# A change to a kernel

A Trainium2 kernel in raw Bass. Each change is traced through the code before it is run; then its result is given, and at the end why.

## The inputs

From the reference program:

~~~python
D_MODEL = 1024
BATCH = 1
SEQ = 128
DEPTH = 2
DEC_BATCH = 1
DEC_SEQ = 128
PAST_LEN = 128
GRID_W = 64
MA_HEADS = 4
MA_DK = 128
MA_DV = 128
MA_CHUNK = 64
NA_HEADS = 8
NA_DH = 64
NA_KR_MAX = 8
NA_KC = 16
NA_QB = 16
NA_KB = NA_QB + NA_KC
CTX_QBLOCK = 128
HG_HEADS = 4
HG_DK = 128
HG_DV = 128
HG_CHUNK = 32
BRANCH_W = 512
MA_W = MA_HEADS * MA_DK
NA_W = NA_HEADS * NA_DH
HG_W = HG_HEADS * HG_DK
N_GROUPS = 4
EXP_PER_GROUP = 4
N_EXPERTS = N_GROUPS * EXP_PER_GROUP
TOP_K_INNER = 2
D_EXPERT = 512
ROPE_BASE = 10000.0
LN_EPS = 1e-5
RMS_EPS = 1e-6
DEEPNORM_ALPHA = (2 * DEPTH) ** 0.25
DEEPNORM_BETA = (8 * DEPTH) ** -0.25
IN_SIZES = (MA_W, MA_W, MA_HEADS * MA_DV, MA_HEADS * MA_DV,
            MA_HEADS, MA_HEADS, MA_HEADS, MA_HEADS,
            NA_W, NA_W, NA_W,
            HG_W, HG_W, HG_W, HG_HEADS * HG_DV, HG_HEADS * HG_DV,
            D_MODEL, D_MODEL, D_MODEL)
N_IN = sum(IN_SIZES)
kernel_name = "hybrid_mlstm_natten_hgrn2_hmoe_diffusion_step"
~~~

The reference program's inputs, by name, type and shape:

~~~text
x_prompt: float32 [1, 128, 1024]
x_sample: float32 [1, 128, 1024]
c: float32 [1, 1024]
cache_na_k: float32 [1, 2, 8, 128, 64]
cache_na_v: float32 [1, 2, 8, 128, 64]
state_mlstm_C: float32 [1, 2, 2, 4, 128, 128]
state_mlstm_n: float32 [1, 2, 2, 4, 128]
state_mlstm_m: float32 [1, 2, 2, 4]
state_hgrn: float32 [1, 2, 2, 4, 128, 128]
c_ctx: float32 [1024]
w_mod: float32 [2, 1024, 6144]
b_mod: float32 [2, 6144]
w_in: float32 [2, 1024, 9232]
b_in: float32 [2, 9232]
mlstm_fbias: float32 [2, 2, 4]
hgrn_lb_logits: float32 [2, 2, 512]
na_rpb: float32 [2, 8, 15, 31]
w_branch: float32 [2, 3, 512, 1024]
w_out: float32 [2, 1024, 1024]
ln_g: float32 [2, 2, 1024]
ln_b: float32 [2, 2, 1024]
w_rg: float32 [2, 1024, 4]
w_re: float32 [2, 1024, 16]
w_e1: float32 [2, 16, 1024, 512]
w_e3: float32 [2, 16, 1024, 512]
w_e2: float32 [2, 16, 512, 1024]
~~~

## The kernel

This version passes the check below. Parts that the changes do not touch are left out, as marked.

~~~python
from contextlib import ExitStack
import numpy as np
import concourse.bass as bass
# ... lines 4 to 9 stand in the diff
P = 128
D = 1024
DEPTH = 2
G = 2
KT = D // P
W = 512
# ... lines 16 to 18 left out
BT = W // P
NE = 16
FE = 512
# ... lines 22 to 25 left out
ALPHA = (2 * DEPTH) ** 0.25
QSCALE = DK ** -0.5
NSCALE = NAD ** -0.5
RING = 3
SLOT = KT * W
# ... lines 31 to 36 stand in the diff
GATES_COL = 2048
GATE_BUF = [CF_F, CF_B, CQ, CI, AQ, AK]
LEVELS = [64, 32, 16, 8, 4, 2, 1]
NL = len(LEVELS)
MOD_COLS = {0: 0, 1: 4, 2: 8, 3: 12, 6: 16, 7: 20, 8: 24, 9: 28}
MOD_ROWS = {4: 0, 5: 1, 10: 2, 11: 3}
SHIFT, SCALE = (0, 16), (8, 24)
def fields(sizes):
    at, out = 0, {}
    for name, n in sizes:
        out[name] = (at, n)
        at += n
# ... lines 49 to 55 stand in the diff
                         ("b_rows", W), ("past", DEPTH)])
H_ROUNDS = []
for _g in range(G):
    H_ROUNDS += [("prep", _g, 0), ("turn", _g, 0)] + [("level", _g, i) for i in range(NL + 1)] + [("out", _g, 0)]
# ... lines 60 to 90 left out
def build(nc, dram, out):
    ctx = ExitStack()
    with ctx:
        def sb(name, shape, dt=F32):
            return ctx.enter_context(nc.sbuf_tensor(name, shape, dt))
        def sem(name):
# ... lines 97 to 102 stand in the diff
        hT = sb("hT", [P, KT, G * P])
        ch = sb("ch", [P, G, 12, W])
        lb = sb("lb", [P, 2, W])
        scT = sb("scT", [P, KT, G])
        scZ = sb("scZ", [P, KT, 4, 8])
        mod = sb("mod", [P, 32, G])
        grow = sb("grow", [8, W])
        hbuf = sb("hbuf", [P, 13 * W])
        o_norm = sb("o_norm", [P, G, W])
        tbuf = sb("tbuf", [P, 8 * W])
# ... lines 113 to 126 left out
        brT = tbuf[:, 0:4 * W].rearrange("p (b k t) -> p b k t", b=2, k=BT)
        em = tbuf[:, 0:2 * W].rearrange("p (d n) -> p d n", d=2)
        dg = tbuf[:, 2 * W:4 * W].rearrange("p (d n) -> p d n", d=2)
        am = tbuf[:, 4 * W:5 * W]
        qTa = tbuf[:, 5 * W:6 * W]
        kTa = tbuf[:, 6 * W:7 * W]
        hs = tbuf[:, 7 * W:8 * W]
# ... lines 134 to 144 stand in the diff
            a = small_at[0]
            small_at[0] += n
            v = sm[:, a:a + n]
            if len(shape) == 2:
# ... lines 149 to 174 left out
        r_mx, r_p, r_m1, r_m2, r_e, r_w = (small(G) for _ in range(6))
        r_pre = small(G)
        r_sel, r_o1, r_o2, r_le, r_eq, r_in = (small(G, 4) for _ in range(6))
        r_x = small(G, 4, 4)
# ... lines 179 to 184 stand in the diff
            return ap.rearrange("p (h n) -> p h n", h=HEADS)
        def over_heads(ap):
            return ap.unsqueeze(1).to_broadcast([P, HEADS, P])
        def over_cols(ap, n=P):
            return ap.unsqueeze(2).to_broadcast([P, 4, n])
        def c_(name):
            a, n = CONST[name]
            return const[:, a:a + n]
# ... lines 193 to 195 left out
        ident, ones = c_("ident"), c_("ones")
        level_mask = c_("level_mask").bitcast(U8).rearrange("p (d i n) -> p d i n", d=2, i=NL)
        tri = [c_("tri_f"), c_("tri_b")]
        rest = [c_("rest_f"), c_("rest_b")]
# ... lines 200 to 211 left out
        slot_loaded = [sem(f"slot_loaded{i}") for i in range(RING)]
        bias_loaded = [sem(f"bias_loaded{i}") for i in range(RING)]
        slot_used = sem("slot_used")
# ... lines 215 to 244 left out
        grep_filled = sem("grep_filled")
        grep_ready = sem("grep_ready")
        ln_var = sem("ln_var")
        ln_rstd = sem("ln_rstd")
# ... lines 249 to 265 stand in the diff
        y_stored = sem("y_stored")
        N_STATE = 4 * 16
        class Chain:
            def __init__(self, eng, s, per, index=0):
                self.eng, self.s, self.per, self.index, self.n = eng, s, per, index, 0
            def __call__(self, ins, alone=None):
                self.n += 1
                ins.then_inc(self.s, 1)
                self.eng.wait_ge(self.s, self.index * self.per + self.n)
                if alone is not None:
                    self.eng.sem_inc(alone, 1)
            def close(self):
                assert self.n <= self.per, (self.s, self.n)
                if self.n < self.per:
                    self.eng.sem_inc(self.s, self.per - self.n)
# ... lines 281 to 289 stand in the diff
        def half(l, n, i=0):
            return l * halves + (half_before[n] + i + 1)
        def in_order(h_round, t_round, q):
            for n in range(NH):
# ... lines 294 to 298 left out
        T_CHUNK = {(kind, g): c for g in range(G) for kind, c in (("turn", AK), ("read_f", AV), ("na_turn", BK), ("na_out", BV))}
        block = ctx.enter_context(nc.Block())
        @block.sync
        def _(sp):
# ... lines 303 to 309 stand in the diff
                sp.dma_start(lb_e, dram["lb_logits"]).then_inc(ldata_loaded, 16)
                sp.dma_start(ldata[:, :], dram["ldata"][l]).then_inc(ldata_loaded, 16)
                for i in range(N_MOD):
                    load(l, i, i % RING)
                for c in range(N_IN):
                    load(l, N_MOD + c, c % RING)
                    sp.wait_ge(proj_read, l * (2 * N_IN) + (2 * c + 2))
                    sp.dma_start(bias_ring[:, c % RING, :], dram["b_in"][l * N_IN + c]).then_inc(bias_loaded[c % RING], 16)
                for i in range(N_MOD + N_IN, FIRST_EXPERT_SLOT):
                    load(l, i, i % RING)
                    if i == N_MOD + N_IN:
                        sp.wait_ge(h_dve, l * NH + NH)
                        sp.wait_ge(h_act, l * NH + NH)
                        sp.wait_ge(h_pool, l * NH + NH)
                        sp.wait_ge(state_stored, l * N_STATE + N_STATE)
# ... lines 325 to 335 stand in the diff
            sp.wait_ge(y_stored, 16 * G)
            sp.wait_ge(kv_stored, 32 * DEPTH)
            sp.wait_ge(state_stored, N_STATE * DEPTH)
            sp.wait_ge(hgrn_stored, 16 * DEPTH)
# ... lines 340 to 347 stand in the diff
                pe.wait_ge(slot_loaded[i % RING], arrived(l, i))
                return ring[:, i % RING, :].rearrange("p (k n) -> p k n", k=KT)
            def turn(b, src):
                for j in range(4):
                    mm = pe.transpose(psum[:, b, j * P:(j + 1) * P], src[:, j * P:(j + 1) * P], ident)
                return mm
            def turn_x(l, sub):
                pe.wait_ge(x_ready, l * 2 + (sub + 1))
                for g in range(G):
                    for b in range(2):
                        turn(2 * g + b, x[:, g, b * W:(b + 1) * W]).then_inc(xt_filled, 1)
                pe.wait_ge(xt_read, l * 8 + (4 * sub + 4))
            def gate_row(l, sub, half_, g):
# ... lines 361 to 368 stand in the diff
            with pe.Fori(0, DEPTH) as l:
                pe.wait_ge(ldata_loaded, l * 32 + 32)
                def h_round(n):
                    kind, g, i = H_ROUNDS[n]
# ... lines 373 to 376 left out
                    if kind in ("prep", "gate"):
                        pe.sem_inc(h_pe, 1)
                    if kind == "turn":
                        turn(EX, ch[:, g, CQ, :])
                        turn(EX + 1, ch[:, g, CF_F, :])
                        turn(PP, ch[:, g, CF_B, :]).then_inc(h_pe, 1)
# ... lines 383 to 504 left out
                for q in range(QUARTERS):
# ... lines 506 to 512 left out
                    if part:
                        mm.then_inc(slot_used if g else proj_filled, 1)
# ... lines 515 to 517 left out
                for b, src in enumerate((AO, BQ, CG)):
# ... lines 519 to 528 left out
                    for g in range(G):
                        for hf in range(2):
                            if b:
                                pe.wait_ge(br_added, l * 12 + (4 * (b - 1) + 2 * g + hf + 1))
# ... lines 533 to 535 left out
                            mm.then_inc(slot_used if (g, hf) == (1, 1) else br_filled, 1)
                for g in range(G):
                    for b in range(2):
                        pe.wait_ge(br_added, l * 12 + (8 + 2 * g + b + 1))
                        turn(4 + 2 * g + b, y[:, g, b * W:(b + 1) * W]).then_inc(yt_filled, 1)
                pe.wait_ge(yt_ready, l * 4 + 4)
                for hf in range(2):
                    w = slot(l, N_MOD + N_IN + N_BR + hf)
                    for g in range(G):
# ... lines 545 to 547 left out
                        for k in range(KT):
                            mm = pe.matmul(bank(2 * hf + g), hT[:, k, g * P:(g + 1) * P], w[:, k, :],
                                           start=(k == 0), stop=(k == KT - 1))
                        mm.then_inc(slot_used if g else out_filled, 1 + hf * g)
                turn_x(l, 1)
                for g in range(G):
                    for k in range(KT):
# ... lines 555 to 594 stand in the diff
            act.activation(mod[:, 0:KT, :], scT[:, :, :], ACT.Exp, scale=-1.0).then_inc(exp_c, 1)
            with act.Fori(0, DEPTH) as l:
                link = Chain(act, act_chain, 16, l)
                act.wait_ge(lb_max, l + 1)
                act.activation(lb_e, lb_e, ACT.Exp).then_inc(lb_exp, 1)
                def h_round(n):
# ... lines 601 to 608 left out
                    elif kind == "turn":
                        act.activation(k_T[:, 0, :], bank(EX + 1), ACT.Copy)
                        act.activation(k_T[:, 1, :], bank(PP), ACT.Copy).then_inc(h_act, 1)
                    elif kind == "level":
                        act.activation(decay, bank(EX, 2), ACT.Exp).then_inc(h_act, 1)
                    elif kind == "out":
# ... lines 615 to 622 left out
                        act.activation(h4b, h4b, ACT.Exp, scale=-0.5).then_inc(h_act, 1)
                    elif kind == "gate":
                        act.wait_ge(proj_read, proj(l, CG, g))
                        act.activation(hbuf[:, 0:W], ch[:, g, CG, :], ACT.Exp, scale=-1.0).then_inc(h_act, 1)
                def t_round(n):
                    kind, g, i = T_ROUNDS[n]
                    act.wait_ge(t_pe, l * NT + (n + 1))
                    if kind == "forget":
                        act.wait_ge(t_half, half(l, n, 0))
                        act.activation(fn, fn, ACT.Exp).then_inc(t_back, 1)
                        act.wait_ge(t_half, half(l, n, 1))
                        act.activation(fn, fn, ACT.Ln).then_inc(t_act, 1)
                    elif kind == "decay":
# ... lines 636 to 644 left out
                        act.activation(ex[:, :, g, :], mt[:, :, g, :], ACT.Exp, scale=-1.0).then_inc(t_act, 1)
# ... lines 646 to 652 left out
                    elif kind == "norm_state":
# ... lines 654 to 659 left out
                        act.sem_inc(t_act, 1)
                    elif kind == "gate":
                        act.wait_ge(proj_read, proj(l, AO, g))
                        act.activation(am, ch[:, g, AO, :], ACT.Exp, scale=-1.0).then_inc(t_act, 1)
                    elif kind == "na_turn":
                        act.activation(na_qT, bank(T), ACT.Copy, scale=NSCALE).then_inc(t_act, 1)
                    elif kind == "na_scores":
                        act.wait_ge(t_half, half(l, n))
                        act.activation(tbuf[:, 0:(1 + g) * W], tbuf[:, 0:(1 + g) * W], ACT.Exp).then_inc(t_act, 1)
                    elif kind == "na_probs" and g == 1:
                        act.activation(na_pT[:, 1, :], bank(T + 1), ACT.Copy).then_inc(t_act, 1)
                    else:
                        act.sem_inc(t_act, 1)
                for q in range(QUARTERS):
# ... lines 674 to 680 left out
                    if q % 2 and c >= 12:
                        act.wait_ge(proj_read, proj(l, c, g))
                        act.wait_ge(sig_done, l * 12 + ((c - 12) * 2 + g + 1))
                        act.activation(sig, ch[:, g, GATE_BUF[c - 12], :], ACT.Exp, scale=-1.0).then_inc(sig_exp, 1)
                act.wait_ge(kv_stored, l * 32 + 32)
                for b in range(3):
                    act.wait_ge(br_turned, l * 3 + (b + 1))
                    if b == 2:
                        act.wait_ge(slot_used, used(l, N_MOD + N_IN))
                    act.activation(tbuf[:, (b % 2) * 1024:(b % 2) * 1024 + 1024].rearrange("p (b n) -> p b n", b=2),
                                   bank(T, 2), ACT.Copy).then_inc(br_ready, 1)
                for g in range(G):
                    for b in range(2):
                        act.wait_ge(yt_filled, l * 4 + (2 * g + b + 1))
                        act.activation(hT[:, 4 * b:4 * b + 4, g * P:(g + 1) * P],
                                       bank(4 + 2 * g + b).rearrange("p (k n) -> p k n", k=4), ACT.Copy).then_inc(yt_ready, 1)
                def finish(sub):
                    for n in range(4 * sub, 4 * sub + 4):
                        act.wait_ge(grep_filled, l * 8 + (n + 1))
                        act.wait_ge(out_added, l * 8 + (n + 1))
                        act.activation(grep, bank(4 + n % 2), ACT.Copy).then_inc(grep_ready, 1)
                    for g in range(G):
                        act.wait_ge(ln_var, l * 4 + (2 * sub + g + 1))
# ... lines 704 to 724 stand in the diff
        def _(dve):
            tt, ts, stt = dve.tensor_tensor, dve.tensor_scalar, dve.scalar_tensor_tensor
            dve.sem_inc(ldata_free, 1)
            dve.sem_inc(x_ready, 1)
# ... lines 729 to 736 stand in the diff
            ts(mod[:, 0:KT, :], mod[:, 0:KT, :], 1.0, None, ALU.add).then_inc(dve_tick, 1)
            dve.wait_ge(dve_tick, 2)
            dve.reciprocal(mod[:, 0:KT, :], mod[:, 0:KT, :]).then_inc(dve_tick, 1)
            dve.wait_ge(dve_tick, 3)
            tt(scT[:, :, :], scT[:, :, :], mod[:, 0:KT, :], ALU.mult).then_inc(dve_tick, 1)
            dve.wait_ge(dve_tick, 4)
            for j in range(4):
                ins = dve.tensor_copy(scZ[:, :, j, 2 * j:2 * j + 2], scT[:, :, :])
            ins.then_inc(silu_c, 1)
            with dve.Fori(0, DEPTH) as l:
# ... lines 747 to 750 left out
                for j in range(DEPTH):
                    ins = tt(lb_e[:, :, j, :], lb_e[:, :, j, :], lb_m, ALU.subtract)
                ins.then_inc(lb_max, 1)
# ... lines 754 to 758 left out
                dve.wait_ge(slot_used, used(l, N_MOD - 1))
# ... lines 760 to 764 left out
                def modulate(sub):
                    for n in range(4):
                        dve.wait_ge(xt_filled, l * 8 + (4 * sub + n + 1))
                        g, b = n // 2, n % 2
                        for j in range(4):
                            k = 4 * b + j
                            ins = ts(hT[:, k, g * P:(g + 1) * P], psum[:, n, j * P:(j + 1) * P],
                                     mod[:, SCALE[sub] + k, g:g + 1], mod[:, SHIFT[sub] + k, g:g + 1], ALU.mult, ALU.add)
                        ins.then_inc(xt_read, 1)
                modulate(0)
                def h_round(n):
                    kind, g, i = H_ROUNDS[n]
                    dve.wait_ge(h_pe, l * NH + (n + 1))
                    if kind == "prep":
                        dve.wait_ge(h_exp, l * G + (g + 1))
                        link(ts(hsig, hsig, 1.0, None, ALU.add))
                        dve.reciprocal(hsig, hsig).then_inc(h_sigmoid, 1)
# ... lines 782 to 812 left out
                def t_round(n):
# ... lines 814 to 830 left out
                    elif kind == "cumsum":
                        flat = [v.rearrange("p d g h -> p (d g h)") for v in (bc, ig)]
# ... lines 833 to 839 left out
                    elif kind == "decay":
                        for d in range(2):
                            ins = tt(heads(em[:, d, :]), over_heads(mask[1 - d]), heads(bank(T + d)), ALU.subtract)
                            if g == 0:
                                last = (P - 1) * (1 - d)
                                ins = tt(ws[:, d, :], ig[:, d, g, :], heads(bank(T + d))[:, :, last], ALU.subtract)
# ... lines 846 to 850 left out
                    elif kind == "scores":
                        for d in range(2):
                            ins = tt(em[:, d, :], em[:, d, :], bank(T), ALU.mult)
                        ins.then_inc(t_dve, 1)
                    elif kind == "read_f":
                        den = psum[:, T + 1, 0:8].rearrange("p (d h) -> p d h", d=2)
# ... lines 857 to 869 left out
                    elif kind in ("read_b", "inter_b"):
                        terms = [(T, rr[:, 1, :])] + [(T + 1, wi[:, 0, 1, :])] * g if kind == "read_b" else [(T, wi[:, 1, 1, :])]
                        for j, (b, s) in enumerate(terms):
                            link(tt(heads(am), heads(bank(b)), over_cols(s), ALU.mult))
                            ins = tt(hs, hs, am, ALU.add)
# ... lines 875 to 930 left out
                for b in range(3):
                    for g in range(G):
                        for hf in range(2):
# ... lines 934 to 939 left out
                            yh = y[:, g, hf * W:(hf + 1) * W]
# ... lines 941 to 946 left out
                def finish(sub):
                    for hf in range(2):
                        for g in range(G):
                            n = 4 * sub + 2 * hf + g
                            dve.wait_ge(grep_ready, l * 8 + (n + 1))
                            if sub == 0:
                                if g:
                                    dve.wait_ge(slot_used, used(l, N_MOD + N_IN + N_BR + hf))
                                else:
                                    dve.wait_ge(out_filled, l * 2 + (hf + 1))
# ... lines 957 to 962 left out
                            stt(out=xh, in0=xh, scalar=ALPHA, in1=lnt[:, 0, 0:W], op0=ALU.mult, op1=ALU.add).then_inc(out_added, 1)
                    dve.wait_ge(out_added, l * 8 + (4 * sub + 5))
                    dve.wait_ge(ln_loaded, l * 32 + (16 * sub + 16))
                    for g in range(G):
# ... lines 967 to 969 left out
                        ts(rstd, bn2[:, 1:2], LN_EPS, None, ALU.add).then_inc(ln_var, 1)
# ... lines 971 to 973 left out
                        ins = tt(x[:, g, :], x[:, g, :], lnb[:, 1, :], ALU.add)
                        if g:
                            ins.then_inc(x_ready, 1)
# ... lines 977 to 990 left out
                first_max(r_sel, lg[:, :, 0:4], r_mx)
                tt(r_d, lg[:, :, 0:4], r_mx.unsqueeze(2).to_broadcast([P, G, 4]), ALU.subtract).then_inc(rt_half, 1)
                link(tt(r_x, lg[:, :, 4:20].rearrange("p g (a b) -> p g a b", a=4), r_sel.unsqueeze(3).to_broadcast([P, G, 4, 4]), ALU.mult))
                link(tt(r_le, r_x[:, :, 0, :], r_x[:, :, 1, :], ALU.add))
                link(tt(r_le, r_le, r_x[:, :, 2, :], ALU.add))
                link(tt(r_le, r_le, r_x[:, :, 3, :], ALU.add))
                first_max(r_o1, r_le, r_m1)
# ... lines 998 to 1003 stand in the diff
                dve.wait_ge(rt_exp, l * 2 + 2)
                link(ts(r_w, r_e, 1.0, None, ALU.add))
                link(dve.reciprocal(r_w, r_w))
                link(tt(r_w, r_w, r_p, ALU.mult))
                link(tt(r_e, r_e, r_w, ALU.mult))
                link(tt(r_o1, r_o1, r_w.unsqueeze(2).to_broadcast([P, G, 4]), ALU.mult))
                link(tt(r_o2, r_o2, r_e.unsqueeze(2).to_broadcast([P, G, 4]), ALU.mult))
                link(tt(r_in, r_o1, r_o2, ALU.add))
                for g in range(G):
# ... lines 1013 to 1043 stand in the diff
        @block.gpsimd
        def _(pool):
            tt = pool.tensor_tensor
            pool.wait_ge(start_loaded, 48)
            with pool.Fori(0, DEPTH) as l:
                link = Chain(pool, pool_chain, 64, l)
                pool.wait_ge(ldata_loaded, l * 32 + 32)
                def h_round(n):
                    kind, g, i = H_ROUNDS[n]
                    pool.wait_ge(h_pe, l * NH + (n + 1))
                    if kind == "prep":
# ... lines 1055 to 1063 left out
                        pool.sem_inc(h_pool, 1)
# ... lines 1065 to 1067 left out
                    elif kind == "level":
# ... lines 1069 to 1073 left out
                        else:
                            pool.sem_inc(h_pool, 1)
                    else:
                        pool.sem_inc(h_pool, 1)
                def diagonal(v, g):
                    for d in range(2):
                        ins = tt(heads(dg[:, d, :]), over_heads(ident), over_cols(v[:, d, g, :]), ALU.mult)
                    return ins
                def t_round(n):
# ... lines 1083 to 1093 left out
                    elif kind == "decay" and g == 1:
                        pool.wait_ge(proj_read, proj(l, AK, 1))
                        halves_ = lambda v: v.rearrange("p (h a b n) -> p h a b n", h=4, a=2, b=2)
                        sin = c_("sin").rearrange("p (a b n) -> p a b n", a=2, b=2)
                        for c in (AQ, AK):
                            v = ch[:, 1, c, :]
                            tt(heads(am), heads(v), over_heads(c_("cos")), ALU.mult)
                            for b in range(2):
                                ins = tt(halves_(hs)[:, :, :, b, :], halves_(v)[:, :, :, 1 - b, :],
                                         sin[:, :, b, :].unsqueeze(1).to_broadcast([P, 4, 2, 32]), ALU.mult)
                            link(ins)
                            ins = tt(v, am, hs, ALU.add)
                            if c == AQ:
                                link(ins)
                        ins.then_inc(t_pool, 1)
                    elif kind == "read_b" and g == 0:
                        pool.sem_inc(pool_tick, 1)
                        link(pool.tensor_scalar(ws, ws, QSCALE, None, ALU.mult))
                        for d in range(2):
                            ins = tt(heads(dg[:, d, :]), heads(ch[:, 0, AK, :]), over_cols(ws[:, d, :]), ALU.mult)
                        ins.then_inc(t_pool, 1)
                    else:
                        pool.sem_inc(t_pool, 1)
# ... lines 1117 to 1119 left out
def constants():
    i = np.arange(P)
    c = np.zeros((P, N_CONST), np.float32)
    def put(name, v):
        a, n = CONST[name]
        c[:, a:a + n] = np.asarray(v, np.float32).reshape(P, n)
# ... lines 1126 to 1144 left out
    put("level_mask", masks.reshape(P, -1).view(np.float32))
    put("level_f", lv[0])
    put("level_b", lv[1])
    quarter = DK // 4
    inv = (np.float32(10000.0) ** (-np.arange(0, DK // 2, 2, dtype=np.float32) / np.float32(DK // 2))).astype(np.float32)
    cos, sin = np.zeros((P, 2, 2, quarter), np.float32), np.zeros((P, 2, 2, quarter), np.float32)
    for a, pos in enumerate((i // GRID_W, i % GRID_W)):
# ... lines 1152 to 1157 stand in the diff
def bias_index():
    t = np.arange(P)
    r, c = t // GRID_W, t % GRID_W
    start = np.clip(c - 8, 0, GRID_W - 16)
    inside = (c[None, :] >= start[:, None]) & (c[None, :] < start[:, None] + 16)
    dr = r[None, :] - r[:, None] + 7
    dc = np.clip(c[None, :] - c[:, None] + 15, 0, 30)
    return np.where(inside, dr * 31 + dc, -1)
def kernel(**inputs):
# ... lines 1167 to 1173 left out
    stream = np.zeros((DEPTH, SLOTS, P, SLOT), np.float32)
# ... lines 1175 to 1178 left out
    for l in range(DEPTH):
# ... lines 1180 to 1193 left out
        def put(name, a):
            at, n = LDATA[name]
            ldata[l, :a.shape[0], at:at + n] = a.reshape(a.shape[0], n)
# ... lines 1197 to 1240 left out
    dram = {k[3:]: nc.dram_tensor(k, a.shape, mybir.dt.from_np(a.dtype), kind="ExternalInput").ap() for k, a in arrays.items()}
# ... lines 1242 to 1247 left out
~~~

## The check

Each version is built for the chip and then run in the instruction-level simulator with its race detector on. The run must end, and the outputs must be finite and agree with the reference within bounds. A version can fail by a data race, a semaphore race, a deadlock, NaN or inf, wrong values, a read of memory that it has not written, or a refusal by the build. The simulator fills memory that was never written with NaN and refuses most reads of bytes that still belong to an earlier tile. The race detector takes semaphore waits and drains, with what follows from them, as order. Queue order serves between TensorE's matmuls and transposes, except in the row-tile case below; on another engine it does not order a compute instruction's write after an earlier compute instruction's read, whatever the distance. It also counts as data races, when nothing orders them, two engines on one PSUM bank and 32-partition quadrant, reads included; two matmuls from different row tiles of one tiling mode into one bank and quadrant; and two Pool instructions in which different Q7 cores both read or both write the same 16 partitions, the cores being counted from each operand's start partition. A wait on an engine's compute instruction covers its earlier compute instructions. Most reads of SBUF or PSUM bytes last written under another tensor's name are refused, padding included.

## Change 1, to the kernel above

~~~diff
--- before.py
+++ after.py
@@ -4,6 +4,7 @@
 from concourse import mybir
 F32 = mybir.dt.float32
 U8 = mybir.dt.uint8
+I32 = mybir.dt.int32
 ALU = mybir.AluOpType
 ACT = mybir.ActivationFunctionType
 X = mybir.AxisListType.X
@@ -31,6 +32,10 @@
 N_MOD, N_IN, N_BR, N_OUT = 12, 18, 3, 2
 FIRST_EXPERT_SLOT = N_MOD + N_IN + N_BR + N_OUT + 1
 SLOTS = FIRST_EXPERT_SLOT + 3 * NE
+CAP = P // 2
+PASSES = G * P // CAP
+STEPS = PASSES * NE
+USES = SLOTS + (PASSES - 1) * 3 * NE
 assert FIRST_EXPERT_SLOT % RING == 0 and SLOTS % RING == 0 and N_MOD % RING == 0
 CF_F, CF_B, CQ, CI, AQ, AK, AV, AO, BQ, BK, BV, CG = range(12)
 CHUNK_COL = [3600, 4112, 4624, 5136, 0, 512, 1024, 1536, 2064, 2576, 3088, 5648] + [6160 + W * j for j in range(6)]
@@ -49,7 +54,7 @@
     return out, at
 CONST, N_CONST = fields([("ident", P), ("ones", P), ("tri_f", P), ("tri_b", P), ("rest_f", P), ("rest_b", P),
                          ("below", P), ("above", P), ("level_f", NL * P), ("level_b", NL * P),
-                         ("cos", P), ("sin", P),
+                         ("cos", P), ("sin", P), ("iota", CAP),
                          ("level_mask", 2 * NL * P // 4)])
 LDATA, N_LDATA = fields([("C0", 2 * W), ("S0", 2 * W), ("rpb", 2 * W), ("ck", W), ("cv", W), ("w_gates", KT * 16),
                          ("w_route", KT * 20), ("b_gates", 16), ("fbias", 8), ("n0", 8), ("m0", 16), ("b_mod", 32),
@@ -97,6 +102,7 @@
             return ctx.enter_context(nc.semaphore(name))
         ring = sb("ring", [P, RING, SLOT])
         bias_ring = sb("bias_ring", [P, RING, W])
+        fullest = sb("fullest", [P, 1], I32)
         const = sb("const", [P, N_CONST])
         ldata = sb("ldata", [P, N_LDATA])
         x = sb("x", [P, G, D])
@@ -134,11 +140,22 @@
         na_s, na_pT, na_cT, na_qT, na_kT = em, dg, am, qTa, kTa
         chf = ch[:, :, :, :].rearrange("p g c n -> p (g c n)")
         y_moe = chf[:, 0:4 * W].rearrange("p (g n) -> p g n", g=G)
-        den_e = chf[:, 4 * W:6 * W].rearrange("p (g n) -> p g n", g=G)
-        hid = chf[:, 6 * W:8 * W].rearrange("p (g n) -> p g n", g=G)
-        hidT = chf[:, 8 * W:10 * W].rearrange("p (g n) -> p g n", g=G)
+        h2tok = chf[:, 4 * W:8 * W].rearrange("p (g n) -> p g n", g=G)
         lb_e = chf[:, 10 * W:14 * W].rearrange("p (d j n) -> p d j n", d=2, j=DEPTH)
         lb_m = chf[:, 14 * W:16 * W].rearrange("p (d n) -> p d n", d=2)
+        xs = tbuf[:, 0:W]
+        xgT = tbuf[:, W:2 * W].rearrange("p (k s) -> p k s", k=KT)
+        esig = tbuf[:, 2 * W:2 * W + FE // 2]
+        ehid = tbuf[:, 2 * W + FE // 2:3 * W]
+        ehidT = tbuf[:, 3 * W:3 * W + FE // 2]
+        e_sel = tbuf[:, 3 * W + FE // 2:4 * W].rearrange("p (g n) -> p g n", g=G)
+        e_out = tbuf[:, 4 * W:5 * W]
+        e_selT = tbuf[:, 5 * W:5 * W + G * P].rearrange("p (g n) -> p g n", g=G)
+        e_pick = tbuf[:, 5 * W + G * P:5 * W + G * P + G * CAP].rearrange("p (g n) -> p g n", g=G)
+        rank = tbuf[:, 6 * W:6 * W + G * NE].rearrange("p (g n) -> p g n", g=G)
+        sent = tbuf[:, 6 * W + 32:6 * W + 32 + G * NE].rearrange("p (g n) -> p g n", g=G)
+        total = tbuf[:, 6 * W + 64:6 * W + 64 + NE]
+        most = tbuf[:, 6 * W + 80:6 * W + 81]
         small_at = [0]
         def small(*shape):
             n = int(np.prod(shape))
@@ -179,6 +196,7 @@
         gw = small(G, NE)
         psum = ctx.enter_context(nc.psum_tensor("psum", [P, 8, W], F32))
         PJ, EX, PP, T = 0, 2, 4, 6
+        SPREAD = [(6, 7), (3, 2)]
         def bank(b, n=1):
             return psum[:, b, :] if n == 1 else psum[:, b:b + n, :]
         def heads(ap):
@@ -249,17 +267,31 @@
         rt_filled = sem("rt_filled")
         rt_half = sem("rt_half")
         rt_exp = sem("rt_exp")
-        gate_ready = sem("gate_ready")
-        up_filled = sem("up_filled")
+        h2_turned = sem("h2_turned")
+        h2_ready = sem("h2_ready")
+        sent_ready = sem("sent_ready")
+        ranked = sem("ranked")
+        fullest_ready = sem("fullest_ready")
+        rank_moved = sem("rank_moved")
+        pick_ready = sem("pick_ready")
+        gathered = sem("gathered")
+        xs_ready = sem("xs_ready")
+        xg_turned = sem("xg_turned")
+        xg_ready = sem("xg_ready")
         up_exp = sem("up_exp")
         hid_ready = sem("hid_ready")
         hid_turned = sem("hid_turned")
         hidT_ready = sem("hidT_ready")
-        down_filled = sem("down_filled")
-        down_added = sem("down_added")
+        sel_ready = sem("sel_ready")
+        sel_turned = sem("sel_turned")
+        selT_ready = sem("selT_ready")
+        eout_ready = sem("eout_ready")
+        spread = sem("spread")
+        spread_added = sem("spread_added")
         dve_chain, pool_chain, act_chain = sem("dve_chain"), sem("pool_chain"), sem("act_chain")
         moe_chain = sem("moe_chain")
-        dve_tick, pool_tick = sem("dve_tick"), sem("pool_tick")
+        dve_tick, pool_tick, act_tick, pe_tick, sp_tick = (sem(f"{n}_tick") for n in ("dve", "pool", "act", "pe", "sp"))
+        ticks = {nc.vector: dve_tick, nc.scalar: act_tick, nc.tensor: pe_tick, nc.sync: sp_tick}
         kv_stored = sem("kv_stored")
         state_stored = sem("state_stored")
         hgrn_stored = sem("hgrn_stored")
@@ -281,9 +313,28 @@
         def proj(l, c, g):
             return l * (2 * N_IN) + (2 * RING + 2 * c + g + 1)
         def used(l, i):
-            return l * SLOTS + (RING + i + 1)
+            return l * USES + (RING + i + 1)
+        def used_e(l, p, e, j):
+            return l * USES + p * (3 * NE) + e * 3 + (RING + FIRST_EXPERT_SLOT + j + 1)
+        def arrived_e(l, p, e):
+            return l * (USES // RING * 16) + p * (NE * 16) + e * 16 + (FIRST_EXPERT_SLOT // RING + 1) * 16
+        def step(l, p, e):
+            return l * STEPS + p * NE + e
+        def skip(eng, l, p, counts):
+            for s, per in counts:
+                eng.wait_ge(s, (l * PASSES + p) * (NE * per))
+                eng.sem_inc(s, NE * per)
+        def further_passes(eng, l, one_pass, otherwise):
+            eng.wait_ge(fullest_ready, l + 1)
+            eng.sem_inc(ticks[eng], 1)
+            n = eng.value_load(fullest[0:1, 0:1], min_val=0, max_val=G * P)
+            with eng.Fori(1, PASSES) as p:
+                with eng.If(n > p * CAP):
+                    one_pass(p)
+                with eng.Else():
+                    otherwise(p)
         def arrived(l, i):
-            return l * (SLOTS // RING * 16) + (i // RING + 1) * 16
+            return l * (USES // RING * 16) + (i // RING + 1) * 16
         N_HALF = {"forget": 2, "decay": 1, "na_scores": 1}
         half_before = [sum(N_HALF.get(r[0], 0) for r in T_ROUNDS[:n]) for n in range(NT)]
         halves = sum(N_HALF.get(r[0], 0) for r in T_ROUNDS)
@@ -303,7 +354,7 @@
             for dst, src in ((const[:, :], dram["const"]), (x[:, :, :], dram["x"]), (scT[:, :, :], dram["c_cols"])):
                 sp.dma_start(dst, src).then_inc(start_loaded, 16)
             def load(l, i, j):
-                sp.wait_ge(slot_used, l * SLOTS + (i + 1))
+                sp.wait_ge(slot_used, l * USES + (i + 1))
                 sp.dma_start(ring[:, j, :], dram["stream"][l * SLOTS + i]).then_inc(slot_loaded[j], 16)
             with sp.Fori(0, DEPTH) as l:
                 sp.wait_ge(ldata_free, l + 1)
@@ -325,11 +376,18 @@
                         sp.dma_start(lnb, dram["ln"][l * 2]).then_inc(ln_loaded, 16)
                 sp.wait_ge(x_ready, l * 2 + 2)
                 sp.dma_start(lnb, dram["ln"][l * 2 + 1]).then_inc(ln_loaded, 16)
-                with sp.Fori(0, NE) as e:
+                def expert_pass(p):
+                    with sp.Fori(0, NE) as e:
+                        for j in range(3):
+                            sp.wait_ge(slot_used, used_e(l, p, e, j - RING))
+                            sp.dma_start(ring[:, j, :], dram["stream"][l * SLOTS + e * 3 + (FIRST_EXPERT_SLOT + j)])\
+                              .then_inc(slot_loaded[j], 16)
+                def no_pass(p):
                     for j in range(3):
-                        sp.wait_ge(slot_used, l * SLOTS + e * 3 + (FIRST_EXPERT_SLOT + j + 1))
-                        sp.dma_start(ring[:, j, :], dram["stream"][l * SLOTS + e * 3 + (FIRST_EXPERT_SLOT + j)])\
-                          .then_inc(slot_loaded[j], 16)
+                        sp.wait_ge(slot_loaded[j], arrived_e(l, p, -1))
+                        sp.sem_inc(slot_loaded[j], 16 * NE)
+                expert_pass(0)
+                further_passes(sp, l, expert_pass, no_pass)
             sp.wait_ge(x_ready, 2 * DEPTH + 1)
             for g in range(G):
                 sp.dma_start(out["y"][g], x[:, g, :]).then_inc(y_stored, 16)
@@ -340,8 +398,6 @@
         @block.tensor
         def _(pe):
             pe.sem_inc(slot_used, RING)
-            pe.sem_inc(down_filled, 4)
-            pe.sem_inc(hid_turned, 2)
             pe.wait_ge(start_loaded, 48)
             pe.wait_ge(silu_c, 1)
             def slot(l, i):
@@ -361,8 +417,10 @@
                 n = 4 * sub + 2 * half_ + g
                 if n in (0, 1):
                     pe.wait_ge(yt_ready, l * 4 + 4)
-                elif n in (4, 5):
-                    pe.wait_ge(hidT_ready, l * (2 * NE) + 2 * NE)
+                elif n == 4:
+                    pe.wait_ge(xg_ready, step(l, PASSES, 0))
+                elif n == 5:
+                    pe.wait_ge(eout_ready, step(l, PASSES, 0))
                 else:
                     pe.wait_ge(grep_ready, l * 8 + (n - 1))
                 pe.matmul(bank(4 + n % 2), ident[0:8, n:n + 1].to_broadcast([8, P]), grow[:, :], start=True, stop=True).then_inc(grep_filled, 1)
@@ -555,40 +613,91 @@
                         mm = pe.matmul(psum[:, T, g * 20:g * 20 + 20], hT[:, k, g * P:(g + 1) * P], w_route[:, k, :],
                                        start=(k == 0), stop=(k == KT - 1))
                 mm.then_inc(rt_filled, 1)
-                with pe.Fori(0, NE) as e:
-                    i = l * NE + e
+                for g in range(G):
+                    for b in range(2):
+                        for j in range(4):
+                            mm = pe.transpose(psum[:, 2 * g + b, j * P:(j + 1) * P], hT[:, 4 * b + j, g * P:(g + 1) * P], ident)
+                        mm.then_inc(h2_turned, 1)
+                pe.wait_ge(sent_ready, l + 1)
+                flat = sent.rearrange("p g n -> p (g n)")
+                pe.matmul(psum[:, T, 0:G * NE], rest[1], flat, start=True, stop=True)
+                pe.matmul(psum[:, T, G * NE:2 * G * NE], ones, flat, start=True, stop=True).then_inc(ranked, 1)
+                pe.wait_ge(h2_ready, l * 4 + 4)
+                def w_up(j):
+                    return ring[:, j, :].rearrange("p (k n) -> p k n", k=KT)
+                w_down = ring[:, 2, :].rearrange("p (k n) -> p k n", k=BT)
+                halves_of = [slice(0, CAP), slice(CAP, P)]
+                def gather(n):
+                    pe.wait_ge(pick_ready, n + 1)
                     for g in range(G):
-                        pe.wait_ge(hid_ready, i * 2 + (g + 1))
-                        for j in range(2):
-                            pe.wait_ge(slot_loaded[j], l * (SLOTS // RING * 16) + e * 16 + (FIRST_EXPERT_SLOT // RING + 1) * 16)
-                            w = ring[:, j, :].rearrange("p (k n) -> p k n", k=KT)
-                            for k in range(KT):
-                                mm = pe.matmul(bank(2 * g + j), hT[:, k, g * P:(g + 1) * P], w[:, k, :],
-                                               start=(k == 0), stop=(k == KT - 1))
-                            if g:
-                                mm.then_inc(slot_used, 1)
-                        if not g:
-                            mm.then_inc(up_filled, 1)
-                    pe.wait_ge(gate_ready, l + 1)
-                    pe.wait_ge(slot_loaded[2], l * (SLOTS // RING * 16) + e * 16 + (FIRST_EXPERT_SLOT // RING + 1) * 16)
-                    w = ring[:, 2, :].rearrange("p (k n) -> p k n", k=BT)
+                        for hf in range(2):
+                            mm = pe.matmul(psum[halves_of[hf], 2, :], e_pick[:, g, :], h2tok[:, g, hf * W:(hf + 1) * W],
+                                           start=(g == 0), stop=(g == 1))
+                    mm.then_inc(gathered, 1)
+                def turn_tokens(n):
+                    pe.wait_ge(xs_ready, n + 1)
+                    pe.wait_ge(xg_ready, n)
+                    turn(4, xs).then_inc(xg_turned, 1)
+                def up(j, p, e):
+                    pe.wait_ge(slot_loaded[j], arrived_e(l, p, e))
+                    for k in range(KT):
+                        for hf in range(2):
+                            mm = pe.matmul(psum[halves_of[hf], j, 0:FE // 2], xgT[:, k, :], w_up(j)[:, k, hf * (FE // 2):(hf + 1) * (FE // 2)],
+                                           start=(k == 0), stop=(k == KT - 1))
+                    mm.then_inc(slot_used, 1)
+                def expert(p, e, last=False):
+                    n = step(l, p, e)
+                    up(1, p, e)
+                    pe.wait_ge(sel_ready, n + 1)
+                    pe.wait_ge(spread_added, n * 4)
                     for g in range(G):
-                        pe.wait_ge(hid_ready, i * 2 + (g + 3))
-                        turn(4 + g, hid[:, g, :]).then_inc(hid_turned, 1)
-                        pe.wait_ge(hidT_ready, i * 2 + (g + 1))
+                        mm = pe.transpose(psum[:, 3, g * P:(g + 1) * P], e_sel[:, g, :], ident)
+                    mm.then_inc(sel_turned, 1)
+                    if not last:
+                        gather(n + 1)
+                    pe.wait_ge(hid_ready, n + 1)
+                    pe.wait_ge(eout_ready, n)
+                    for j in range(2):
+                        mm = pe.transpose(psum[:, 5, j * P:(j + 1) * P], ehid[:, j * P:(j + 1) * P], ident)
+                    mm.then_inc(hid_turned, 1)
+                    if not last:
+                        turn_tokens(n + 1)
+                    pe.wait_ge(hidT_ready, n + 1)
+                    pe.wait_ge(slot_loaded[2], arrived_e(l, p, e))
+                    for k in range(BT):
                         for hf in range(2):
-                            pe.wait_ge(down_added, i * 4 + (2 * g + hf + 1))
-                            for k in range(BT):
-                                mm = pe.matmul(bank(6 + hf), hidT[:, g, k * P:(k + 1) * P], w[:, k, hf * W:(hf + 1) * W],
-                                               start=(k == 0), stop=(k == BT - 1))
-                            if (g, hf) == (1, 1):
-                                mm.then_inc(slot_used, 1)
-                            else:
-                                mm.then_inc(down_filled, 1)
+                            mm = pe.matmul(psum[halves_of[hf], 5, :], ehidT[:, (k % 2) * P + (k // 2) * CAP:(k % 2) * P + (k // 2) * CAP + CAP],
+                                           w_down[:, k, hf * W:(hf + 1) * W], start=(k == 0), stop=(k == BT - 1))
+                    mm.then_inc(slot_used, 1)
+                    if not last:
+                        pe.wait_ge(xg_ready, n + 2)
+                        up(0, p, e + 1)
+                    pe.wait_ge(selT_ready, n + 1)
+                    pe.wait_ge(eout_ready, n + 1)
+                    for g in range(G):
+                        for hf in range(2):
+                            pe.matmul(bank(SPREAD[g][hf]), e_selT[halves_of[hf], g, :], e_out[halves_of[hf], :], start=True, stop=True)\
+                              .then_inc(spread, 1)
+                def expert_pass(p):
+                    n = step(l, p, 0)
+                    pe.wait_ge(spread_added, n * 4)
+                    gather(n)
+                    turn_tokens(n)
+                    pe.wait_ge(xg_ready, n + 1)
+                    up(0, p, 0)
+                    with pe.Fori(0, NE - 1) as e:
+                        expert(p, e)
+                    expert(p, NE - 1, last=True)
+                def no_pass(p):
+                    pe.wait_ge(slot_used, used_e(l, p, 0, -1))
+                    pe.sem_inc(slot_used, 3 * NE)
+                    skip(pe, l, p, ((gathered, 1), (xg_turned, 1), (sel_turned, 1), (hid_turned, 1), (spread, 4)))
+                expert_pass(0)
+                further_passes(pe, l, expert_pass, no_pass)
                 for hf in range(2):
                     for g in range(G):
                         gate_row(l, 1, hf, g)
-                pe.wait_ge(down_added, l * (4 * NE) + (4 * NE + 2))
+                pe.wait_ge(spread_added, step(l, PASSES, 0) * 4)
         @block.scalar
         def _(act):
             act.wait_ge(start_loaded, 48)
@@ -704,21 +813,44 @@
                         link(act.activation(rstd, rstd, ACT.Ln))
                         act.activation(rstd, rstd, ACT.Exp, scale=-0.5).then_inc(ln_rstd, 1)
                 finish(0)
+                for g in range(G):
+                    for b in range(2):
+                        act.wait_ge(h2_turned, l * 4 + (2 * g + b + 1))
+                        act.activation(h2tok[:, g, b * W:(b + 1) * W], bank(2 * g + b), ACT.Copy).then_inc(h2_ready, 1)
                 for i, v in enumerate((r_d, r_e)):
                     act.wait_ge(rt_half, l * 2 + (i + 1))
                     act.activation(v, v, ACT.Exp).then_inc(rt_exp, 1)
-                with act.Fori(0, NE) as e:
-                    i = l * NE + e
-                    for g in range(G):
-                        if g:
-                            act.wait_ge(slot_used, l * SLOTS + e * 3 + (RING + FIRST_EXPERT_SLOT + 2))
-                        else:
-                            act.wait_ge(up_filled, i + 1)
-                        act.wait_ge(hid_ready, i * 2 + (g + 1))
-                        act.activation(den_e[:, g, :], bank(2 * g), ACT.Exp, scale=-1.0).then_inc(up_exp, 1)
-                    for g in range(G):
-                        act.wait_ge(hid_turned, i * 2 + (g + 3))
-                        act.activation(hidT[:, g, :], bank(4 + g), ACT.Copy).then_inc(hidT_ready, 1)
+                def tokens_out(n):
+                    act.wait_ge(gathered, n + 1)
+                    act.wait_ge(xg_turned, n)
+                    act.activation(xs, bank(2), ACT.Copy).then_inc(xs_ready, 1)
+                def sigmoid_exp(n, p, e):
+                    act.wait_ge(slot_used, used_e(l, p, e, 0))
+                    act.wait_ge(hid_ready, n)
+                    act.activation(esig, psum[:, 0, 0:FE // 2], ACT.Exp, scale=-1.0).then_inc(up_exp, 1)
+                def expert(p, e, last=False):
+                    n = step(l, p, e)
+                    act.wait_ge(sel_turned, n + 1)
+                    act.wait_ge(spread, n * 4)
+                    act.activation(e_selT.rearrange("p g n -> p (g n)"), psum[:, 3, 0:G * P], ACT.Copy).then_inc(selT_ready, 1)
+                    if not last:
+                        tokens_out(n + 1)
+                    act.wait_ge(hid_turned, n + 1)
+                    act.activation(ehidT, psum[:, 5, 0:FE // 2], ACT.Copy).then_inc(hidT_ready, 1)
+                    act.wait_ge(slot_used, used_e(l, p, e, 2))
+                    act.activation(e_out, bank(5), ACT.Copy).then_inc(eout_ready, 1)
+                    if not last:
+                        sigmoid_exp(n + 1, p, e + 1)
+                def expert_pass(p):
+                    tokens_out(step(l, p, 0))
+                    sigmoid_exp(step(l, p, 0), p, 0)
+                    with act.Fori(0, NE - 1) as e:
+                        expert(p, e)
+                    expert(p, NE - 1, last=True)
+                def no_pass(p):
+                    skip(act, l, p, ((xs_ready, 1), (up_exp, 1), (selT_ready, 1), (hidT_ready, 1), (eout_ready, 1)))
+                expert_pass(0)
+                further_passes(act, l, expert_pass, no_pass)
                 finish(1)
                 link.close()
         @block.vector
@@ -729,8 +861,6 @@
             dve.sem_inc(proj_read, 2 * RING)
             dve.sem_inc(sig_done, 1)
             dve.sem_inc(out_added, 1)
-            dve.sem_inc(hid_ready, 2)
-            dve.sem_inc(down_added, 2)
             dve.wait_ge(start_loaded, 48)
             dve.memset(scZ[:, :, :, :], 0.0).then_inc(dve_tick, 1)
             dve.wait_ge(exp_c, 1)
@@ -998,6 +1128,12 @@
                 link(stt(out=r_le, in0=r_o1, scalar=NEG, in1=r_le, op0=ALU.mult, op1=ALU.add))
                 first_max(r_o2, r_le, r_m2)
                 tt(r_e, r_m2, r_m1, ALU.subtract).then_inc(rt_half, 1)
+                link(tt(r_in, r_o1, r_o2, ALU.add))
+                for g in range(G):
+                    ins = tt(sent[:, g, :].rearrange("p (a b) -> p a b", a=4), r_sel[:, g, :].unsqueeze(2).to_broadcast([P, 4, 4]),
+                             r_in[:, g, :].unsqueeze(1).to_broadcast([P, 4, 4]), ALU.mult)
+                ins.then_inc(sent_ready, 1)
+                dve.wait_ge(sent_ready, l + 1)
                 dve.wait_ge(rt_exp, l * 2 + 1)
                 link(dve.tensor_reduce(r_p, r_d, X, ALU.add))
                 link(dve.reciprocal(r_p, r_p))
@@ -1013,31 +1149,73 @@
                     link(tt(gw[:, g, :].rearrange("p (a b) -> p a b", a=4), r_sel[:, g, :].unsqueeze(2).to_broadcast([P, 4, 4]),
                             r_in[:, g, :].unsqueeze(1).to_broadcast([P, 4, 4]), ALU.mult))
                 link(dve.memset(y_moe, 0.0))
-                dve.sem_inc(gate_ready, 1)
                 dve.sem_inc(ldata_free, 1)
-                with dve.Fori(0, NE) as e:
-                    i = l * NE + e
-                    mlink = Chain(dve, moe_chain, 6, i)
+                dve.wait_ge(ranked, l + 1)
+                sums = psum[:, T, 0:2 * G * NE].rearrange("p (a g n) -> p a g n", a=2, g=G)
+                link(dve.tensor_copy(total, sums[:, 1, 0, :]))
+                link(ts(rank, sums[:, 0, :, :], 1.0, None, ALU.add))
+                link(tt(rank[:, 1, :], rank[:, 1, :], total, ALU.add))
+                link(tt(rank, rank, sent, ALU.mult))
+                link(ts(rank, rank, -1.0, None, ALU.add))
+                link(tt(total, total, sums[:, 1, 1, :], ALU.add))
+                link(dve.tensor_reduce(most, total, X, ALU.max))
+                ts(fullest[:, :], most, 0.0, None, ALU.add).then_inc(fullest_ready, 1)
+                def pick(n, e):
                     for g in range(G):
-                        dve.wait_ge(up_exp, i * 2 + (g + 1))
-                        den = den_e[:, g, :]
-                        mlink(ts(den, den, 1.0, None, ALU.add))
-                        mlink(dve.reciprocal(den, den))
-                        mlink(tt(den, den, bank(2 * g), ALU.mult))
-                        dve.wait_ge(hid_turned, i * 2 + (g + 1))
-                        tt(hid[:, g, :], den, bank(2 * g + 1), ALU.mult).then_inc(hid_ready, 1)
+                        ins = ts(e_pick[:, g, :], c_("iota"), rank[:, g, bass.ds(e, 1)], None, ALU.is_equal)
+                    ins.then_inc(pick_ready, 1)
+                def select(n, e):
+                    for g in range(G):
+                        ins = ts(e_sel[:, g, :].rearrange("p (a n) -> p a n", a=2), c_("iota").unsqueeze(1).to_broadcast([P, 2, CAP]),
+                                 rank[:, g, bass.ds(e, 1)], gw[:, g, bass.ds(e, 1)], ALU.is_equal, ALU.mult)
+                    ins.then_inc(sel_ready, 1)
+                def tokens_in(n):
+                    dve.wait_ge(xg_turned, n + 1)
+                    dve.tensor_copy(xgT.rearrange("p (h j) s -> p h j s", h=2), bank(4).rearrange("p (j h s) -> p h j s", j=4, h=2))\
+                        .then_inc(xg_ready, 1)
+                def silu(n):
+                    mlink = Chain(dve, moe_chain, 3, n)
+                    dve.wait_ge(up_exp, n + 1)
+                    mlink(ts(esig, esig, 1.0, None, ALU.add))
+                    mlink(dve.reciprocal(esig, esig))
+                    mlink(tt(esig, esig, psum[:, 0, 0:FE // 2], ALU.mult))
+                def expert(p, e, last=False):
+                    n = step(l, p, e)
+                    if not last:
+                        dve.wait_ge(gathered, n + 1)
+                        pick(n + 1, e + 1)
+                    dve.wait_ge(slot_used, used_e(l, p, e, 1))
+                    dve.wait_ge(hid_turned, n)
+                    tt(ehid, esig, psum[:, 1, 0:FE // 2], ALU.mult).then_inc(hid_ready, 1)
+                    if not last:
+                        dve.wait_ge(sel_turned, n + 1)
+                        select(n + 1, e + 1)
+                        tokens_in(n + 1)
+                        silu(n + 1)
                     for g in range(G):
                         for hf in range(2):
-                            n = 2 * g + hf
-                            if n == 3:
-                                dve.wait_ge(slot_used, l * SLOTS + e * 3 + (RING + FIRST_EXPERT_SLOT + 3))
-                            else:
-                                dve.wait_ge(down_filled, i * 3 + (n + 5))
+                            dve.wait_ge(spread, n * 4 + (2 * g + hf + 1))
                             yh = y_moe[:, g, hf * W:(hf + 1) * W]
-                            stt(out=yh, in0=bank(6 + hf), scalar=gw[:, g, bass.ds(e, 1)], in1=yh, op0=ALU.mult, op1=ALU.add)\
-                                .then_inc(down_added, 1)
-                    mlink.close()
-                dve.wait_ge(down_added, l * (4 * NE) + (4 * NE + 2))
+                            tt(yh, yh, bank(SPREAD[g][hf]), ALU.add).then_inc(spread_added, 1)
+                def expert_pass(p):
+                    n = step(l, p, 0)
+                    pick(n, 0)
+                    select(n, 0)
+                    tokens_in(n)
+                    silu(n)
+                    dve.sem_inc(dve_tick, 1)
+                    with dve.Fori(0, NE - 1) as e:
+                        expert(p, e)
+                    expert(p, NE - 1, last=True)
+                def next_pass(p):
+                    ts(rank, rank, -float(CAP), None, ALU.add).then_inc(rank_moved, 1)
+                    dve.wait_ge(rank_moved, l * (PASSES - 1) + p)
+                    expert_pass(p)
+                def no_pass(p):
+                    dve.sem_inc(rank_moved, 1)
+                    skip(dve, l, p, ((pick_ready, 1), (sel_ready, 1), (xg_ready, 1), (hid_ready, 1), (spread_added, 4), (moe_chain, 3)))
+                expert_pass(0)
+                further_passes(dve, l, next_pass, no_pass)
                 finish(1)
                 dve.wait_ge(x_ready, l * 2 + 3)
                 link.close()
@@ -1152,6 +1330,7 @@
         ang = pos.astype(np.float32)[:, None] * inv[None, :]
         cos[:, a, 0] = cos[:, a, 1] = np.cos(ang)
         sin[:, a, 0], sin[:, a, 1] = -np.sin(ang), np.sin(ang)
+    put("iota", np.broadcast_to(np.arange(CAP), (P, CAP)))
     put("cos", cos)
     put("sin", sin)
     return c
~~~

### Trace

1. Inventory, in diff order.
- I32. CAP=64, PASSES=4, STEPS=64, USES=84+144=228.
- `iota` in CONST (+256 B); `fullest` [P,1] int32.
- `den_e`, `hid`, `hidT` leave chf; `h2tok` takes chf 4W:8W; expert tiles go into tbuf 0..6W+81.
- SPREAD banks (6,7) and (3,2). New semaphores and ticks; `used`, `arrived` rescaled; `used_e`, `arrived_e`, `step`, `skip`, `further_passes`.
- SP: loads per pass. `gate_row` waits for n=4, 5.
- PE: hT turned back to tokens, ranks by matmul, gather/up/down/spread. ACT and DVE counterparts. The initial increments of the old semaphores go.
- DVE: `sent`, `rank`, `fullest`, pick/select; `moe_chain` 6 to 3.

2. Ring counts. FIRST_EXPERT_SLOT = 36, so a layer uses 36+4*48 = 228 slots and each ring slot gets 76 loads, 1216 counts. `arrived_e(0,0,0)` = 13*16 = 208, the 13th load of slot j, which is right; `arrived_e(0,1,0)` = 464 = 208+256. PE increments `slot_used` for up(0), up(1), down, then up(0) of the next expert, matching `used_e` with j=0,1,2. SP waits `used_e(l,p,e,j-RING)`, the previous use of that slot. Counts agree.

3. Skipped passes. `skip` waits for (l*4+p)*16*per and adds 16*per. Each counted semaphore has one owner: PE gathered, xg_turned, sel_turned, hid_turned, spread; ACT xs_ready, up_exp, selT_ready, hidT_ready, eout_ready; DVE pick_ready, sel_ready, xg_ready, hid_ready, spread_added, moe_chain. All per-step names are covered. SP waits `arrived_e(l,p,-1)` (p=1: 448, the end of pass 0) before its 256, so no DMA increment is loose beside it. `rank_moved` advances 3 per layer either way.

4. Does the pipeline deadlock? Step n: PE up(1), sel transpose, gather(n+1), hid transpose, turn_tokens(n+1), down, up(0,n+1), spread. gather(n+1) needs pick_ready n+2, which DVE issues first in its expert after gathered n+1. turn_tokens(n+1) needs xs_ready n+2 from ACT, after selT. up(0,n+1) needs xg_ready n+2; DVE's tokens_in precedes silu, whose exp waits for that up(0). DVE's spread adds come last and need ACT's e_out, issued before sigmoid_exp. For e=0, 7 and 14 the shape is the same; the last expert drops every n+1 part on all three engines. No cycle.

5. PSUM banks.
- Bank 0: up(0,n+1) follows hid_ready n+1, which covers silu(n).
- Bank 1: up(1) follows the previous hid_ready.
- Bank 2: gather(n+1) follows spread_added n*4; the spread into it follows xs_ready n+2.
- Bank 3: the sel transpose follows the same spread_added; its spread follows selT_ready.
- Bank 4: turn waits xg_ready.
- Bank 5: hid transpose waits eout_ready n, down waits hidT_ready.
- Banks 6 and 7 follow spread_added.

First trip: banks 0 to 3 were read by ACT, closed by `pe.wait_ge(h2_ready, l * 4 + 4)`; bank 6 held sums read by DVE before pick, closed by pick_ready.

6. Row tiles. Spread uses K=64 at partitions 0 and 64: hf=0 writes banks 6 and 3, hf=1 writes 7 and 2, so different row tiles never share a bank. Could the four `spread` increments count out of order? The TensorE page of the Trainium skill states that matmuls complete in program order, even packed ones. That supports the waits n*4+1..4, though the check qualifies queue order across row tiles. A small doubt remains.

7. Zero regions. Gather, up and down interleave two groups in one bank at partitions 0-63 and 64-127. The Trainium skill's PSUM page says a first matmul clears bits only in the quadrants it writes, so the halves are independent. The two rank matmuls share bank 6 and quadrants, but neither accumulates.

8. Values. turn(4) gives bank 4 as (j h s); k = 4h+j, as the copy to xgT arranges. ehid holds feature half hf at partitions 64hf; after the transposes, feature hf*256+j*128 sits at j*128+hf*64, and down uses k%2=j, k//2=hf. e_sel duplicates its 64 columns, so e_selT has both halves. rank = (preceding+1)*sent-1, giving -1 for unsent tokens, which never match iota. `rest_b`'s fill is left out; any strict order gives unique ranks 0 and up. Empty slots give zero rows. Bank 2 is fully written before ACT copies it.

9. SBUF hazards.
- e_pick rewritten after gathered n+1; e_sel after sel_turned n+1.
- xgT after up(1)'s slot_used and xg_turned.
- esig after hid_ready n+1.
- ehid after hid_turned n; ehidT after hid_turned n+1, later in PE order than the previous down.
- e_out and e_selT after spread n*4; xs after xg_turned.
- `rank` moved in the next pass: its last readers precede sel_ready, which feeds the spread that DVE awaited.
- r_in rewritten: closed by `dve.wait_ge(sent_ready, l + 1)`.

10. Does y_moe lose an order with the removed down_added wait? A later step's add follows spread, behind PE's spread_added n*4. For finish(1), DVE waits grep_ready, behind gate_row, which waits only xg_ready. With any skipped pass, DVE's own `skip` waits spread_added to the full earlier count, which closes it. Only if all four passes run (over 192 of 256 tokens at one expert) is that wait absent; balanced routing averages 32.

11. `fullest`: written by DVE, read after fullest_ready. Its layer 1 rewrite follows finish(1) and the next layer's loads, so the older register loads are ordered. chf: SP's early lb_e load hits 10W:14W, clear of y_moe and h2tok. tbuf tiles do not overlap (e_pick ends at 5W+384). The lnb load waits on the h rounds, which points to hbuf, but its definition is left out.

12. Legality. `select` takes two fp32 pointer scalars, one dtype; each DVE op has at most one PSUM input; all start at partition 0. PSUM writes are fp32. The link bound and the SBUF total include left-out lines: eight links and under 300 bytes are added. The printed buffers already come to about 205 KiB, so space is a residual risk that cannot be settled.

13. Forecast. No certain fault was found. The riskiest new access is the DVE add on a bank just written by one of two row tiles; `dve.wait_ge(spread, n * 4 + (2 * g + hf + 1))` orders it, given completion in program order. A pass is expected, with remaining doubt on increments across row tiles and on unseen capacity.

Verdict before the run: it passes the check (chance of passing: 69 in 100).

### Result

The version passed the check.

## Why change 1 passed

A near version deadlocked:

~~~text
DeadlockException: Deadlock detected!
simulate(): machine quiescent with 11 timeline(s) still parked — deadlock:
  Core 0: DVE waits for an instruction of its own.
  The program has branches, so an instruction said to be still to come may never run.
  Core 0: DVE is stuck at I-5833 (TensorScalarPtr, kernel.py:1093): dve_chain (Sem174) is 203 and must be >= 204. DVE I-3903 (TensorTensor, kernel.py:880) adds 1 on each pass of its loop, and DVE is stuck in that loop at I-5833; 218 more instructions would add to it.
[cut]
~~~

From that version to this one:

~~~diff
--- before.py
+++ after.py
@@ -268,5 +268,4 @@
         rt_half = sem("rt_half")
         rt_exp = sem("rt_exp")
-        gate_ready = sem("gate_ready")
         h2_turned = sem("h2_turned")
         h2_ready = sem("h2_ready")
@@ -274,4 +273,5 @@
         ranked = sem("ranked")
         fullest_ready = sem("fullest_ready")
+        rank_moved = sem("rank_moved")
         pick_ready = sem("pick_ready")
         gathered = sem("gathered")
@@ -1204,11 +1204,14 @@
                     tokens_in(n)
                     silu(n)
+                    dve.sem_inc(dve_tick, 1)
                     with dve.Fori(0, NE - 1) as e:
                         expert(p, e)
                     expert(p, NE - 1, last=True)
                 def next_pass(p):
-                    link(ts(rank, rank, -float(CAP), None, ALU.add))
+                    ts(rank, rank, -float(CAP), None, ALU.add).then_inc(rank_moved, 1)
+                    dve.wait_ge(rank_moved, l * (PASSES - 1) + p)
                     expert_pass(p)
                 def no_pass(p):
+                    dve.sem_inc(rank_moved, 1)
                     skip(dve, l, p, ((pick_ready, 1), (sel_ready, 1), (xg_ready, 1), (hid_ready, 1), (spread_added, 4), (moe_chain, 3)))
                 expert_pass(0)
~~~

The easiest place to break is the bookkeeping of an instruction that sits under `If`. `Chain` counts `self.n` when the code is traced and waits for `self.index * self.per + self.n`; `close()` fills up only `self.per - self.n`. By the code, one `link` call therefore stands for exactly one increment per layer.

The near version had `link(ts(rank, rank, -float(CAP), ...))` inside `next_pass`. That body runs only when `n > p * CAP`, in a loop over p = 1, 2, 3, so it runs 0 to 3 times while the trace counts one. Its message reports `dve_chain` at 203 with 204 needed, and DVE waiting for itself. One missing increment fits no further pass having run; I-5833 is likely the wait after the next link, in `finish(1)`. Had it run more than once, the count would be ahead and later waits would open early (not run).

The passing version gives the move its own semaphore. `next_pass` increments `rank_moved` and waits for `l * (PASSES - 1) + p`; `no_pass` does `dve.sem_inc(rank_moved, 1)`. Both arms add one per p, so each layer adds three, and the waits are 1, 2, 3, then 4, 5, 6. The other per-step semaphores are evened out the same way by `skip`, and `slot_used` and `slot_loaded` by the `no_pass` bodies of PE and SP.

On a chip. No chip run of this version is shown, and a pass in the simulator leaves that open.

The trace in hindsight. The forecast was right. Step 3 decided it: it checked the counts that `skip` adds for a pass not run, and that `rank_moved` advances 3 per layer either way. It did not ask what a `link` under the branch would have done, and the last step named the spread adds as the riskiest access instead. No step's conclusion is false; step 10's "waits only xg_ready" fits n=4 alone, since n=5 waits `eout_ready`, but neither waits for `spread_added`. The result settles the doubts on space and on the spread increments for this checker. Step 10's doubt over `y_moe` when all four passes run was probably not exercised: the near run points to no further pass on the same check, so that path counts as not run. Steps 8, 11 and 12 rested partly on left-out lines.

To carry over. When work moves under a runtime branch or into a loop, check that every semaphore it increments and that a later wait counts on gains the same amount in both arms and on each trip. A helper that counts its increments at trace time must not be called there, unless, like `mlink` in `silu`, its index moves with the trip and the other arm adds its count.
